# A change to a kernel

A Trainium2 kernel in raw Bass. Each change is traced through the code before it is run; then its result is given, and at the end why.

## The inputs

From the reference program:

~~~python
D_MODEL = 1024
BATCH = 1
SEQ = 512
DEPTH = 1
MEM_LEN = 256
HEAD_DIM = 64
NSA_HEADS = 16
NSA_KV_GROUPS = 4
NSA_HPG = NSA_HEADS // NSA_KV_GROUPS
CMP_LEN = 32
CMP_STRIDE = 16
CMP_HIDDEN = 256
SEL_BLOCK = 64
SEL_TOPK = 8
WINDOW = 512
Q_BLOCK = 128
ROPE_THETA = 500000.0
ROPE_DIM = HEAD_DIM // 4
RNN_WIDTH = D_MODEL
RNN_BLOCKS = 16
RNN_BLOCK_DIM = RNN_WIDTH // RNN_BLOCKS
CONV_WIDTH = 4
RGLRU_C = 8.0
XATTN_HEADS = 4
XATTN_WIDTH = XATTN_HEADS * HEAD_DIM
D_FF = 4 * D_MODEL
N_BRANCHES = 3
RMS_EPS = 1e-6
NSA_Q = NSA_HEADS * HEAD_DIM
NSA_KV = NSA_KV_GROUPS * HEAD_DIM
NSA_GATES = NSA_HEADS * 3
IN_WIDTHS = (NSA_Q, NSA_KV, NSA_KV, NSA_KV, NSA_KV, NSA_KV, NSA_KV, NSA_GATES,
             RNN_WIDTH, RNN_WIDTH, XATTN_WIDTH, N_BRANCHES * D_MODEL)
D_IN = sum(IN_WIDTHS)
DEPTH_2 = 2
SSM_WIDTH = 512
SSM_GROUP = 16
SSM_GROUPS = SSM_WIDTH // SSM_GROUP
SSM_STATE = 64
LOG_DT_MIN = math.log(1e-3)
LOG_DT_MAX = math.log(1e-1)
ATTN_HEADS = 8
D_FF_2 = 2816
def setup_inputs(seed=0):
    out = dict(first_inputs(seed))
    for name, value in second_inputs(seed + 1).items():
        if name != "x":
            out[name + "_2"] = value
    return out
def setup_inputs(seed=0):
    import zlib
    import numpy as np
    out = dict(_drawn_inputs(seed))
    spreads = {}
    factors = {'g_mix': 7.248,
     'cmp_pos_k': 8.0,
     'cmp_pos_v': 28.111,
     'b_rg_a': 8.0,
     'b_rg_i': 8.0,
     'g_mem': 8.0,
     'g_mlp': 2.957,
     'g_final': 2.69,
     'mod_b_2': 2.959,
     'norm_pre_2': 4.381,
     'norm_post_2': 5.799,
     'ssm_a_re_2': 64.0,
     'ssm_a_im_2': 12.371,
     'ssm_log_dt_2': 17.417,
     'ssm_b_re_2': 22.168,
     'ssm_b_im_2': 27.854,
     'ssm_c_re_2': 24.095,
     'ssm_c_im_2': 24.708}
    for name, (base, spread) in spreads.items():
        noise = np.random.default_rng([zlib.crc32(name.encode()), seed]).standard_normal(out[name].shape)
        drawn = base * np.exp(spread * noise) if base else spread * noise
        out[name] = __import__('jax').numpy.asarray(drawn.astype(out[name].dtype))
    for name, factor in factors.items():
        out[name] = (out[name] * factor).astype(out[name].dtype)
    return out
~~~

## The kernel

This version passes the check below. Parts that the changes do not touch are left out, as marked.

~~~python
import itertools
import math
from contextlib import ExitStack
import numpy as np
import concourse.bass as bass
from concourse import mybir
F32 = mybir.dt.float32
F32R = mybir.dt.float32r
BF16 = mybir.dt.bfloat16
ALU = mybir.AluOpType
ACT = mybir.ActivationFunctionType
AX = mybir.AxisListType
NEG = -1e30
EPS = 1e-6
SC = 0.125
# ... lines 16 to 21 left out
    at = 0
# ... lines 23 to 29 left out
NPR = _cols(PR, [("g_mix", 8), ("g_mlp", 8), ("g_final", 8), ("g_mem", 8), ("conv_w", 32), ("conv_b", 8),
                 ("b_a", 8), ("b_i", 8), ("lam", 8), ("mod_b", 144), ("npre", 48), ("npost", 48), ("c", 8),
                 ("fb", 16), ("are", 64), ("aim", 64), ("ldt", 64), ("pos_k", 16), ("pos_v", 16)])
class Done:
    def __init__(self, tag, sem, marks):
        self.tag, self.sem, self.n, self.marks = tag, sem, 0, marks
    def up(self, *names):
        self.n += 1
        for x in names:
            self.marks[x] = (self.tag, self.n)
        return self.sem, 1
# ... lines 41 to 43 left out
    def now(self):
        return self.sem, self.n
# ... lines 46 to 50 left out
        self.m = min(w, 128)
        self.cols = kts * w
SSM_STEPS = [("u", 0)] * 12 + [("h", 0)] + [("f", 0)] * 3 + [
# ... lines 54 to 59 stand in the diff
    S = []
    def add(name, srcs, kts, w, **kw):
        S.append(Stage(name, srcs, kts, w, **kw))
# ... lines 63 to 71 left out
    add("mk", [A["w_mk"]], 8, 256, raw=True, n=256)
# ... lines 73 to 99 left out
    before = None
    for st in S:
        st.b = [b + g for g in range(len(st.srcs))]
        b += len(st.srcs)
        st.o = []
        st.split = []
        st.ahead = []
# ... lines 107 to 112 left out
        st.first = not st.raw and (before is None or before.raw)
        before = st
    for st, nx in zip(S, S[1:] + [None]):
        for g in range(len(st.srcs)):
            more = (st, g + 1) if g + 1 < len(st.srcs) else (nx, 0) if nx is not None and not nx.raw else None
            st.ahead.append(None if st.raw else more)
    return {st.name: st for st in S}, S
def program(nc, A, out, marks_in):
    marks = {}
    ctx = ExitStack()
    with ctx:
        def sb(name, shape, dt=F32):
            return ctx.enter_context(nc.sbuf_tensor(name, shape, dt))
        def sem(name):
            return ctx.enter_context(nc.semaphore(name))
        TE, AC, DV, PO = [Done(x, sem(f"{x}_done"), marks) for x in ("pe", "act", "dve", "pool")]
        dones = {d.tag: d for d in (TE, AC, DV, PO)}
        def at(*name):
            if marks_in is None:
                return TE.sem, 1
            tag, n = marks_in[name]
            return dones[tag].sem, n
        cf = sb("cf", [128, NCF])
        cb_ = sb("cb", [128, NCB], BF16)
        pr = sb("pr", [128, NPR])
        hT = sb("hT", [128, 8, 512])
        XH = sb("XH", [128, 8, 512], F32R)
# ... lines 140 to 150 stand in the diff
        st = sb("st", [128, 80])
        with nc.sbuf_tensor("HH", [128, 8, 512], F32R) as HH, nc.sbuf_tensor("HL", [128, 8, 512], F32R) as HL, \
                nc.sbuf_tensor("YT", [128, 8, 512], F32) as YT:
            pass
        with nc.sbuf_tensor("lower", [128, 4096], F32), nc.sbuf_tensor("GH", [128, 4, 512], F32R) as GH, \
                nc.sbuf_tensor("GL", [128, 4, 512], F32R) as GL:
            pass
        BIG = sb("BIG", [128, 16384])
        banks = [ctx.enter_context(nc.psum_tensor(f"pb{i}", [128, 512], F32)) for i in range(8)]
        w_landed = [sem(f"w_landed{i}") for i in range(3)]
        mod_landed = [sem(f"mod_landed{i}") for i in range(2)]
        const_landed, x_landed, w2_landed, rg_landed, mem_landed, xo_landed = [sem(n) for n in (
# ... lines 163 to 170 stand in the diff
            o, n = CF[name]
            return cf[0:rows, o + a:o + (n if b is None else b)]
        def cbf(name, a=0, b=None, rows=128):
            o, n = CB[name]
            return cb_[0:rows, o + a:o + (n if b is None else b)]
        def p(name, i=0, n=1, rows=128):
            o, _ = PR[name]
            return pr[0:rows, o + i:o + i + n]
        def big(at_, *shape):
            n = math.prod(shape)
            v = BIG[:, at_:at_ + n]
            if len(shape) == 2:
                return v.rearrange("p (a b) -> p a b", a=shape[0])
            return v
        def last_mm(name):
            return at("mm", st_of[name].o[-1][-1])
        qT = big(0, 8, 512)
        ksd = big(4096, 4, 512)
        kwd = big(6144, 4, 512)
        V = big(8192, 4, 512)
        yrnn = big(10240, 8, 512)
        kvd = [big(10240, 4, 512), big(12288, 4, 512)]
        kcT = big(14336 + 256, 124)
        Vc = big(14336 + 384, 4, 64)
        gate = big(14336 + 640, 4, 48)
        hcmp = [big(14336 + 832, 2, 124), big(14336 + 1080, 2, 124)]
        w2s = [big(14336 + 1328, 2, 128), big(14336 + 1584, 2, 64)]
        PcTs = [big(14336 + 832 + 512 * i, 512) for i in range(2)]
        PcS = big(14336 + 1856, 124)
        qx = cf[:, CF["ropeC"][0]:CF["ropeC"][0] + 1024].rearrange("p (a b) -> p a b", a=2)
        XP = [big(4096 + 516 * i, 516) for i in range(2)]
        wrg = big(14336, 2048).rearrange("p (a k n) -> p a k n", a=2, k=8)
        memT = big(6144, 8, 256)
        wxo = big(14336, 4, 512)
        kx = big(5376, 2, 256)
        Vx = big(8192, 2, 256)
        ox = big(8704, 2, 512)
        yx = big(4096, 8, 512)
        ym = yrnn
        csil = cols[:, 0:8]
        sp4, u1, u2, u3, nsp8 = [cols[:, 16 + 8 * i:24 + 8 * i] for i in range(5)]
        def newc(i, n=8):
            return cols[:, 64 + i:64 + i + n]
# ... lines 214 to 228 stand in the diff
        craw = wt
        dmask, ksb, mt2 = mreg[:, 0:512], mreg[:, 512:1024], mreg[:, 1024:2048]
        free0 = CF["ropeC"][0]
        Rr, Ri, Rs = [cf[:, free0 + 288 * i:free0 + 288 * i + 288].rearrange("p (g k) -> p g k", g=32) for i in range(3)]
# ... lines 233 to 238 stand in the diff
            eng.wait_ge(lag_stored, 16 * 8 * (l + 1))
            for x in answer_stored:
                eng.wait_ge(x, 16 * 2 * (l + 1))
        def nsa_unit(n):
# ... lines 243 to 245 left out
            b0 = 64 * (h % 2)
            w = 128 * (i + 1)
            ql = qT[b0:b0 + 64, h // 2, i * 128:(i + 1) * 128]
            br = [(ql, ksd[b0:b0 + 64, g, 0:w], w, True, False, lambda kb: V[:, kb, g * 64:(g + 1) * 64]),
                  (ql, kwd[b0:b0 + 64, g, 0:w], w, True, True, lambda kb: V[:, kb, 256 + g * 64:256 + (g + 1) * 64])]
            return dict(i=i, br=br, b0=b0, dst=ql, gates=gate[:, i, 3 * h + 1:3 * h + 3],
                        extra=(Vc[0:31, g, :], PcTs[n4 % 2][0:31, j * 128:(j + 1) * 128], n4))
        def cross_unit(n):
            h, i = n // 4, n % 4
            b0 = 64 * (h % 2)
# ... lines 256 to 268 stand in the diff
            for d in dones.values():
                if d is not own and (marks_in is None or marks_in[("bar", i, d.tag)][1] > 0):
                    eng.wait_ge(*at("bar", i, d.tag))
# ... lines 272 to 275 left out
        def _(sp):
            sp.dma_start(cf[:, :], A["cf"]).then_inc(const_landed, 16)
            sp.dma_start(BIG[:, 0:NCB], A["cb"]).then_inc(const_landed, 16)
            sp.dma_start(pr[:, :], A["pr"]).then_inc(const_landed, 16)
# ... lines 280 to 309 left out
            for s, g in blocks:
                ahead(s.b[g])
                if s.name == "qx":
# ... lines 313 to 317 left out
                    sp.dma_start(big(14336, 2048), A["w_rg"]).then_inc(rg_landed, 16)
# ... lines 319 to 330 left out
        def _(pe):
# ... lines 332 to 351 left out
            def wide_gemm(s, xh, xl, xw):
                tiles = s.o[0] + s.o[1]
                for t, half in ((0, 0), (1, 0), (0, 1), (1, 1), (2, 1), (3, 1), (2, 0), (3, 0)):
# ... lines 355 to 361 left out
                    for k in range(4):
# ... lines 363 to 365 left out
                        cs, dst, fin = slice(512 * k, 512 * k + 512), banks[o % 2][:, :], not first and k == 3
# ... lines 367 to 380 left out
            def gemm(s, xh, xl=None, xw=None):
# ... lines 382 to 385 left out
                for g, b in enumerate(s.b):
# ... lines 387 to 392 left out
                    for t, o in enumerate(s.o[g]):
                        if o >= 2:
                            pe.wait_ge(*at("ev", o - 2))
                        for k in range(kts):
# ... lines 397 to 399 left out
                            if s.tok:
                                dst, cs = banks[o % 2][:, 0:w], slice(k * w, (k + 1) * w)
# ... lines 402 to 408 left out
                            else:
                                dst, cs = banks[o % 2][0:s.m, 0:n], slice(k * w + t * 128, k * w + t * 128 + s.m)
# ... lines 411 to 423 left out
            def run(s, xh, xl=None, xw=None, after=None):
                for whole in gemm(s, xh, xl, xw):
                    if whole:
                        if after is not None:
                            after()
                        tick()
# ... lines 430 to 459 left out
                                                p_tile(n, j)[:, kb * 128:(kb + 1) * 128], c("ident"))
                    x.then_inc(*TE.up(("turn", kind, n, j)))
            def values(kind, n, u):
                b0 = u["b0"]
# ... lines 464 to 478 left out
            def attend(kind, units, between=None, job=None):
                for n, u in enumerate(units):
                    if between is not None:
                        between(n)
                    scores(kind, n, u)
                    if n >= 2:
                        values(kind, n - 2, units[n - 2])
                    if n >= 1:
                        turn(kind, n - 1, units[n - 1])
                    tick()
                    if job is not None:
                        next(job, None)
                n = len(units)
                values(kind, n - 2, units[n - 2])
                turn(kind, n - 1, units[n - 1])
                values(kind, n - 1, units[n - 1])
# ... lines 495 to 548 left out
            def cmp_scores(n):
# ... lines 550 to 554 left out
                for j in (0, 2, 1, 3):
                    h = 4 * g + j
                    b0 = 64 * (h % 2)
# ... lines 558 to 571 left out
                    x = nc.tensor.transpose(banks[2][0:31, j * 128:(j + 1) * 128], PcS[:, j * 31:(j + 1) * 31], c("ident"))
# ... lines 573 to 588 left out
            def gates(j):
# ... lines 590 to 666 left out
            def ffn(l, f):
# ... lines 668 to 670 left out
                extra = ssm_build(l) if f == 0 else iter(())
# ... lines 672 to 692 left out
            def turn_u(l, ft):
                pe.wait_ge(*at("ev", st_of[("u", l)].o[1][1]))
                if ft > 0:
                    pe.wait_ge(*at("u8", l, ft - 1))
                if ft == 0:
                    pe.wait_ge(perm_landed, 16)
# ... lines 699 to 703 left out
                x.then_inc(*TE.up(("ssm_a", l, ft)))
# ... lines 705 to 732 left out
            def turn_y(l, ft):
                for half in range(2):
                    pe.wait_ge(*at("ty", l, ft, half))
                if ft > 0:
                    pe.wait_ge(*at("gy", l, ft - 1))
# ... lines 738 to 743 stand in the diff
                pre(r)
                jobs = {"u": gemm(st_of[("u", l)], XH, XL, xw(r)), "f": gemm(st_of[("f", l)], XH, XL),
                        "v": gemm(st_of[("mv", l)], XH, XL)}
                for what, ft in SSM_STEPS:
                    if what in jobs:
                        next(jobs[what])
                    elif what == "a":
                        turn_u(l, ft)
                    elif what == "b":
                        drive(l, ft)
                    elif what == "c":
                        answer(l, ft)
                    elif what == "d":
                        turn_y(l, ft)
                tiles = itertools.count()
                def turn_f():
                    tile = next(tiles)
                    if tile == 0:
                        pe.wait_ge(*at("f_in", l))
                        for t in range(4):
                            x = nc.tensor.transpose(banks[4][:, 8 * t:8 * t + 8], tmps[6][0:8, t * 128:(t + 1) * 128],
                                                    c("ident")[0:8, 0:8])
                        x.then_inc(*TE.up(("f_out", l)))
                    if tile == 8:
                        pe.wait_ge(*at("log_f", l))
                        for t in range(4):
# ... lines 770 to 782 stand in the diff
                post(r)
                ffn(l, 1)
        @block.scalar
        def _(act):
# ... lines 787 to 791 left out
            act.wait_ge(*AC.now())
            actf(u1, u1, ACT.Exp, scale=-1.0).then_inc(*AC.up(("lam_exp",)))
            def hi(s, g):
# ... lines 795 to 798 left out
                actf(whl[i % 2][0][:, 0:s.cols], wslots[b % 3][:, 0:s.cols], ACT.Copy).then_inc(*AC.up(("hi", b)))
            def evict(s, fn, ahead=True):
# ... lines 801 to 811 left out
            def run(s, fn):
                for _ in evict(s, fn):
                    pass
# ... lines 815 to 823 left out
            def root(r, n, bank=3, done=None):
                act.wait_ge(*(done or at("sq_mm", r, 7)))
                actf(rcol[:, 0:n // 128], banks[bank][:, 0:n // 128], ACT.Sqrt, bias=c("eps")).then_inc(*AC.up(("root", r)))
                act.wait_ge(*at("spread", r))
                act.wait_ge(*at("rst_old", r))
                actf(rst[:, 0:n], banks[4][:, 0:n], ACT.Copy).then_inc(*AC.up(("rst", r)))
            def high(r, k, x, dst, *free):
                for f in free:
                    act.wait_ge(*f)
                actf(dst[:, k, :], x, ACT.Copy).then_inc(*AC.up(("xh", r, k)))
# ... lines 834 to 838 left out
            def copy_to(dst):
                def fn(j, o, bank):
                    act.wait_ge(*at("mm", o))
                    actf(dst(j), bank[:, 0:dst(j).shape[-1]], ACT.Copy).then_inc(*AC.up(("ev", o)))
# ... lines 843 to 848 left out
            def rope_in(first, scale):
                def fn(j, o, bank):
                    r = first + j
                    act.wait_ge(*at("mm", o))
                    if r >= 2:
                        act.wait_ge(*at("rope_out", r - 2))
                    actf(tmps[2 * (r % 2)][:, :], bank[:, :], ACT.Copy, scale=scale).then_inc(
                        *AC.up(("ev", o), ("rope_in", r)))
# ... lines 857 to 880 left out
            def soft(kind, n, u):
# ... lines 882 to 884 left out
                for j, (ql, kr, w, masked, pad, vf) in enumerate(u["br"]):
# ... lines 886 to 888 left out
                    actf(p_tile(n, j)[:, 0:w], banks[3 + j][:, 0:w], ACT.Exp, bias=base[:, j:j + 1],
                         accum_out=base[:, 4 + j:5 + j]).then_inc(*AC.up(("exp", kind, n, j)))
# ... lines 891 to 902 left out
            def attend(kind, units, between=None, job=None):
                for n, u in enumerate(units):
                    if between is not None:
                        between(n)
                    soft(kind, n, u)
                    if n >= 2:
                        result(kind, n - 2, units[n - 2])
                    if n >= 1:
                        turned(kind, n - 1, units[n - 1])
                    if job is not None:
                        next(job, None)
                n = len(units)
                result(kind, n - 2, units[n - 2])
                turned(kind, n - 1, units[n - 1])
                result(kind, n - 1, units[n - 1])
# ... lines 918 to 1109 left out
            def ffn(l, f, before):
# ... lines 1111 to 1113 left out
                extra = ssm_build(l) if f == 0 else iter(())
# ... lines 1115 to 1137 left out
            for l in range(2):
# ... lines 1139 to 1141 left out
                def u_out(at_, o, bank):
# ... lines 1143 to 1145 left out
                    actf(ut[:, :, at_, :], bank[:, :].rearrange("p (g n) -> p g n", g=32), ACT.Copy).then_inc(*AC.up(("ev", o)))
                def f_out(j, o, bank):
                    act.wait_ge(*at("mm", o))
                    actf(tmps[6][0:8, :], bank[0:8, :], ACT.Copy).then_inc(*AC.up(("ev", o), ("f_in", l)))
                jobs = {"u": evict(st_of[("u", l)], u_out), "f": evict(st_of[("f", l)], f_out),
                        "v": evict(st_of[("mv", l)], copy_to(lambda j: Vt[:, j, :]), ahead=False)}
                for what, ft in SSM_STEPS:
                    if what in jobs:
                        next(jobs[what])
                    elif what == "a":
                        act.wait_ge(*at("ssm_a", l, ft))
                        actf(U8[:, ft, :], banks[2][:, :], ACT.Copy).then_inc(*AC.up(("u8", l, ft)))
# ... lines 1158 to 1161 left out
                    elif what == "c":
                        for half in range(2):
# ... lines 1164 to 1166 left out
                            actf(ty[:, :, 64 * half:64 * half + 64].rearrange("p j (g n) -> p j g n", g=4),
                                 banks[5 + half][0:64, :].rearrange("p (g j n) -> p j g n", g=4, j=8), ACT.Copy).then_inc(
                                *AC.up(("ty", l, ft, half)))
                    elif what == "d":
                        gy = tmps[4 + ft % 2]
                        act.wait_ge(*at("ssm_d", l, ft))
                        if ft >= 2:
                            act.wait_ge(*at("gl", l, "y", ft - 2))
                        actf(gy[:, :].rearrange("p (c j) -> p c j", j=8), banks[7][:, :].rearrange("p (j c) -> p c j", j=8),
                             ACT.Gelu_apprx_tanh).then_inc(*AC.up(("gy", l, ft)))
                        act.wait_ge(*AC.now())
                        actf(GH[:, ft, :], gy[:, :], ACT.Copy).then_inc(*AC.up(("gh", l, "y", ft)))
                def glu_out(at_, o, bank):
                    j = 2 * (at_ // 4) + at_ % 2
                    act.wait_ge(*at("mm", o))
                    if at_ % 4 < 2:
                        if j >= 2:
                            act.wait_ge(*at("glu", l, j - 2))
                        actf(tmps[j % 2][:, :], bank[:, :], ACT.Copy).then_inc(*AC.up(("ev", o)))
                    else:
                        actf(ya[:, j, :], bank[:, :], ACT.Sigmoid).then_inc(*AC.up(("ev", o), ("glu_gate", l, j)))
                tiles = 0
                for whole in evict(st_of[("glu", l)], glu_out, ahead=False):
                    tiles += whole
                    if whole and tiles == 3:
                        act.wait_ge(*at("f_x", l))
# ... lines 1193 to 1215 stand in the diff
                    if at_ >= 4:
                        act.wait_ge(*at("gated2", l, at_ - 4))
                    actf(tmps[at_ % 4][:, :], bank[:, :], ACT.Sigmoid).then_inc(*AC.up(("ev", o), ("mg_gate", l, at_)))
# ... lines 1219 to 1222 left out
                def mo_out(j, o, bank):
                    act.wait_ge(*at("mm", o))
                    actf(Y[:, j, :], bank[:, :], ACT.Copy).then_inc(*AC.up(("ev", o)))
                    y_square(r, j, AC.now())
# ... lines 1227 to 1230 left out
        def _(dve):
            v = nc.vector
            tt, ts, stt = v.tensor_tensor, v.tensor_scalar, v.scalar_tensor_tensor
# ... lines 1234 to 1237 left out
            def own():
                dve.wait_ge(*DV.now())
            def log1p_tail(o, a, b, d):
                ts(b, a, 2.0, None, ALU.add).then_inc(*DV.up())
# ... lines 1242 to 1248 left out
                ts(o, b, 1.0 / 15, 1.0 / 13, ALU.mult, ALU.add).then_inc(*DV.up())
                for i in (11, 9, 7, 5, 3, 1):
# ... lines 1251 to 1253 left out
                    ts(o, d, 1.0 / i, None, ALU.add).then_inc(*DV.up())
# ... lines 1255 to 1257 left out
                ts(o, o, 2.0, None, ALU.mult).then_inc(*DV.up())
# ... lines 1259 to 1261 left out
            ts(u1, p("lam", 0, 8), -1.0, 0.0, ALU.mult, ALU.max).then_inc(*DV.up())
# ... lines 1263 to 1288 left out
            def lo(s, g):
                b, i = s.b[g], s.split[g]
                dve.wait_ge(*at("hi", b))
                h, low = whl[i % 2]
# ... lines 1293 to 1307 left out
            def run(s, fn=None):
                for whole in evict(s, fn):
                    if whole:
                        tick()
# ... lines 1312 to 1335 left out
            def k_out(r):
                rope(r, 512, r % 2, c("ropeS"))
                dst = (ksd, kwd)[r // 2]
# ... lines 1339 to 1395 left out
            def scale(kind, n, u):
# ... lines 1397 to 1417 left out
            def attend(kind, units, between=None, job=None):
                for n, u in enumerate(units):
                    if between is not None:
                        between(n)
                    top(kind, n, u)
                    if n >= 1 and len(u["br"]) > 1:
                        turned(kind, n - 1, units[n - 1])
                    scale(kind, n, u)
                    tick()
                    if job is not None:
                        next(job, None)
                if len(u["br"]) > 1:
                    turned(kind, n, u)
# ... lines 1431 to 1547 left out
            def pre(r):
# ... lines 1549 to 1556 left out
                def low(k):
# ... lines 1558 to 1567 left out
            def post(r, res):
# ... lines 1569 to 1575 left out
                def pair(k):
# ... lines 1577 to 1590 left out
            def ssm_build(l):
# ... lines 1592 to 1703 left out
                X, Z = g32(craw[:, 0:512]), g32(craw[:, 512:1024])
# ... lines 1705 to 1806 left out
            def ffn(l, f):
# ... lines 1808 to 1810 left out
                extra = ssm_build(l) if f == 0 else iter(())
# ... lines 1812 to 1831 left out
            for l in range(2):
# ... lines 1833 to 1838 left out
                for what, ft in SSM_STEPS:
# ... lines 1840 to 1845 left out
                    elif what == "b":
# ... lines 1847 to 1865 left out
                            dve.wait_ge(*at("ssm_zero", l))
                        old = [x.rearrange("p (g c) -> p g c", g=8) for x in (S8[ft % 2], R[0], R[2])]
# ... lines 1868 to 1873 stand in the diff
                       p("fb", 8 * l, 8).unsqueeze(1).to_broadcast([128, 4, 8]), ALU.add).then_inc(*DV.up(("f_x", l)))
                    yield
                    yield
                    dve.wait_ge(*at("f_exp", l))
                    log1p_tail(newc(128, 32), newc(32, 32), newc(64, 32), newc(96, 32))
                    yield
                    stt(out=fx, in0=fx, scalar=0.0, in1=newc(128, 32), op0=ALU.min, op1=ALU.subtract).then_inc(
# ... lines 1881 to 1883 left out
                    dve.wait_ge(*at("f_turn", l))
                    own()
# ... lines 1886 to 1911 stand in the diff
                        j = at_ // 2
                        dve.wait_ge(*at("mg_gate", l, at_))
# ... lines 1914 to 1920 left out
        def _(pool):
            gp = nc.gpsimd
            tt = gp.tensor_tensor
            pool.wait_ge(const_landed, 48)
            def own():
                pool.wait_ge(*PO.now())
            def low(r, k, x, *free):
# ... lines 1928 to 1930 left out
                tt(XL[:, k, :], x, XH[:, k, :].bitcast(F32), ALU.subtract).then_inc(*PO.up(("xl", r, k)))
            def rope_c(r, n, t, C):
# ... lines 1933 to 1935 left out
                tt(tmps[t + 1][:, 0:n], tmps[t][:, 0:n], C, ALU.mult).then_inc(*PO.up(("rope_c", r)))
# ... lines 1937 to 1940 left out
            barrier(PO, pool, "proj")
            rope_c("kc", 124, 0, c("cmpC"))
            barrier(PO, pool, "cmp")
            for n in range(64):
# ... lines 1945 to 1947 left out
                gp.tensor_scalar(p_tile(n, 1)[:, 0:w], p_tile(n, 1)[:, 0:w], st[:, 16 * (n % 4) + 13:16 * (n % 4) + 14], None,
                                 ALU.mult).then_inc(*PO.up(("scaled", "nsa", n, 1)))
            barrier(PO, pool, "nsa")
            for j in range(8):
# ... lines 1952 to 1954 left out
                tt(t2[:, :], t2[:, :], tmps[j % 2][:, :], ALU.mult).then_inc(*PO.up())
                own()
                pool.wait_ge(*at("mult", j))
                tt(t2[:, :], t2[:, :], t1[:, :], ALU.mult).then_inc(*PO.up(("gx", j)))
# ... lines 1959 to 1993 left out
            barrier(PO, pool, "mlp")
            barrier(PO, pool, "final")
            def post(r):
                for k in (0, 2, 4, 6):
                    pool.wait_ge(*at("y_scaled", r, k))
                    tt(hT[:, k, :], hT[:, k, :], Y[:, k, :], ALU.add).then_inc(*PO.up(("h_new", r, k)))
# ... lines 2000 to 2014 left out
            for l in range(2):
# ... lines 2016 to 2020 left out
                for i in range(2):
                    gp.memset(S8[i].rearrange("p (g c) -> p g c", g=8)[:, :, 0:1], 0.0).then_inc(*PO.up(("ssm_zero", l)))
                for ft in range(4):
                    rt = rtab[:, ft, :].rearrange("p (g c) -> p g c", g=8)
                    gp.tensor_copy(rt[:, :, 1:64], r8[:, 8 * ft:8 * ft + 8].unsqueeze(2).to_broadcast([128, 8, 63])).then_inc(
                        *PO.up())
                    gp.memset(rt[:, :, 0:1], 0.0).then_inc(*PO.up())
                own()
                for what, ft in SSM_STEPS:
                    if what == "b":
                        R = [tmps[k][:, :] for k in range(4)]
                        pool.wait_ge(*at("rotated", l, ft, 0))
                        tt(R[0], R[0], R[1], ALU.add).then_inc(*PO.up(("turned", l, ft, 0)))
                        pool.wait_ge(*at("rotated", l, ft, 1))
                        tt(R[2], R[2], R[3], ALU.subtract).then_inc(*PO.up(("turned", l, ft, 1)))
                    elif what == "d":
                        pool.wait_ge(*at("gh", l, "y", ft))
                        tt(GL[:, ft, :], tmps[4 + ft % 2][:, :], GH[:, ft, :].bitcast(F32), ALU.subtract).then_inc(
                            *PO.up(("gl", l, "y", ft)))
# ... lines 2040 to 2053 stand in the diff
                        *PO.up(("gated2", l, 2 * j + 1)))
                    own()
                    pool.wait_ge(*at("gated2", l, 2 * j))
                    tt(mg[:, j, :], ya[:, j, :], yb[:, j, :], ALU.add).then_inc(*PO.up(("mg", l, j)))
                for k in range(8):
                    low(("mg", l), k, mg[:, k, :])
# ... lines 2060 to 2062 left out
            PO.note(("bar", "end", "pool"))
    return marks
def _consts():
# ... lines 2066 to 2069 left out
    put("ident", np.eye(128))
# ... lines 2071 to 2080 left out
        S = np.zeros((128, len(pos)), np.float32)
# ... lines 2082 to 2086 left out
    C, S = rope(np.arange(512))
    put("ropeC", C)
    put("ropeS", S)
    C, S = rope(np.arange(NCMP) * 16 + 31)
# ... lines 2091 to 2123 left out
def _layout(I):
# ... lines 2125 to 2127 left out
    pr = np.zeros((128, NPR), np.float32)
# ... lines 2129 to 2167 left out
    k2 = f("w_cmp_k2")[0].reshape(2, 128, 64).transpose(1, 0, 2)
# ... lines 2169 to 2176 left out
    mk = f("w_mem_kv")[0]
# ... lines 2178 to 2189 left out
    S = lambda fn: np.stack([fn(l) for l in range(2)])
# ... lines 2191 to 2229 left out
~~~

## The check

Each version is built for the chip and then run in the instruction-level simulator with its race detector on. The run must end, and the outputs must be finite and agree with the reference within bounds. A version can fail by a data race, a semaphore race, a deadlock, NaN or inf, wrong values, a read of memory that it has not written, or a refusal by the build. The simulator fills memory that was never written with NaN and refuses most reads of bytes that still belong to an earlier tile. The race detector takes semaphore waits and drains, with what follows from them, as order. Queue order serves between TensorE's matmuls and transposes, except in the row-tile case below; on another engine it does not order a compute instruction's write after an earlier compute instruction's read, whatever the distance. It also counts as data races, when nothing orders them, two engines on one PSUM bank and 32-partition quadrant, reads included; two matmuls from different row tiles of one tiling mode into one bank and quadrant; and two Pool instructions in which different Q7 cores both read or both write the same 16 partitions, the cores being counted from each operand's start partition. A wait on an engine's compute instruction covers its earlier compute instructions. Most reads of SBUF or PSUM bytes last written under another tensor's name are refused, padding included.

## Change 1, to the kernel above

~~~diff
--- before.py
+++ after.py
@@ -54,6 +54,8 @@
     ("a", 0), ("a", 1), ("b", 0), ("v", 0), ("v", 0), ("b", 1), ("v", 0), ("a", 2), ("v", 0), ("v", 0), ("c", 0), ("v", 0),
     ("b", 2), ("v", 0), ("d", 0), ("c", 1), ("v", 0), ("a", 3), ("b", 3), ("v", 0), ("d", 1), ("v", 0), ("v", 0), ("c", 2),
     ("d", 2), ("g", 0), ("c", 3), ("v", 0), ("d", 3)]
+FOX_STEPS = [("s", m) for m in range(8)] + [("f", 0)] + [("s", m) for m in range(8, 12)] + [("r", 0)] + [
+    ("s", m) for m in range(12, 16)] + [("f", 1)] + [("t", n) for n in range(3)] + [("r", 1)] + [("t", n) for n in range(3, 18)]
 SSM_LOADS = [("si", 0), ("si", 1), "v", ("so", 0), ("si", 2), ("si", 3), ("so", 1), ("so", 2), ("so", 3)]
 BUILD_A, BUILD_K, BUILD_B, BUILD_T = 16, 33, 34, 45
 def plan(A, ssm_in, ssm_out):
@@ -140,11 +142,16 @@
         XL = sb("XL", [128, 8, 512], F32R)
         wslots = [sb(f"w{i}", [128, 2048]) for i in range(3)]
         whl = [(sb(f"wh{i}", [128, 2048], F32R), sb(f"wl{i}", [128, 2048], F32R)) for i in range(2)]
+        with nc.sbuf_tensor("rows0", [128, 512], F32R) as rows0, nc.sbuf_tensor("rows1", [128, 512], F32R) as rows1, \
+                nc.sbuf_tensor("pick", [128, 8, 128], F32R) as pick:
+            pass
         mreg = sb("mreg", [128, 2304])
         mslots = [mreg[:, 768 * i:768 * i + 768] for i in range(2)]
         macc = mreg[:, 1536:2304]
         modc = [sb(f"modc{i}", [128, 24]) for i in range(6)]
         tmps = [sb(f"tmp{i}", [128, 512]) for i in range(7)]
+        with nc.sbuf_tensor("crow", [128, 512], F32R) as crow:
+            pass
         rst = sb("rst", [128, 512])
         rcol = sb("rcol", [128, 4])
         cols = sb("cols", [128, 400])
@@ -163,8 +170,8 @@
             "const_landed", "x_landed", "w2_landed", "rg_landed", "mem_landed", "xo_landed")]
         zero_stored, drive_stored, lag_stored = [sem(n) for n in ("zero_stored", "drive_stored", "lag_stored")]
         answer_stored = [sem(f"answer_stored{i}") for i in range(2)]
-        perm_landed, ssm_landed, forget_landed, out_landed = [sem(n) for n in (
-            "perm_landed", "ssm_landed", "forget_landed", "out_landed")]
+        perm_landed, ssm_landed, out_landed = [sem(n) for n in (
+            "perm_landed", "ssm_landed", "out_landed")]
         ssm_in, ssm_out = [nc.dram_tensor(n, (2, 4, 128, 2048), F32, kind="Internal").ap() for n in ("ssm_in", "ssm_out")]
         st_of, stages = plan(A, ssm_in, ssm_out)
         def c(name, a=0, b=None, rows=128):
@@ -214,15 +221,14 @@
         Y = YT[:, :, :]
         Vt = big(0, 4, 512)
         rtab = big(2048, 4, 512)
-        qA = big(8192, 8, 512)
-        kA = big(4096, 8, 512)
+        q2 = big(8192, 4, 512)
+        k2 = big(10240, 4, 512)
         U8 = big(8192, 4, 512)
         S8 = [big(10240 + 512 * i, 512) for i in range(2)]
         ty = BIG[0:64, 11264:12288].rearrange("p (j n) -> p j n", j=8)
         cosT, sinT = big(12288, 2048), big(14336, 2048)
         ut = mreg[:, 0:2048].rearrange("p (g t n) -> p g t n", g=32, t=4)
         ya = big(12288, 8, 512)
-        ao = big(2048, 4, 512)
         yb = big(8192, 8, 512)
         mg = big(4096, 8, 512)
         braw, wt, ccat, cx, mt1 = big(12288, 1024), big(13312, 1024), big(14336, 512), big(14848, 512), big(15360, 1024)
@@ -233,6 +239,11 @@
         krp, kip, skr, ski = [cf[:, free0 + 864 + 32 * i:free0 + 896 + 32 * i] for i in range(4)]
         perm = cf[:, free0 + 992:free0 + 1120]
         r8 = newc(176, 32)
+        rows = [rows0, rows1]
+        ncol, sh, lns = newc(32, 32), newc(64, 32), newc(96, 32)
+        nmx, sums = st[:, 0:32], st[:, 32:64]
+        def stat(pr, i, par):
+            return 16 * (pr // 2) + 4 * i + 2 * (pr % 2) + par
         def ssm_stored(eng, l):
             eng.wait_ge(zero_stored, 16 * 7 * (l + 1))
             eng.wait_ge(drive_stored, 16 * 4 * (l + 1))
@@ -256,13 +267,6 @@
             br = [(qx[b0:b0 + 64, h // 2, i * 128:(i + 1) * 128], kx[b0:b0 + 64, h // 2, :], 256, False, False,
                    lambda kb: Vx[:, kb, h * 64:(h + 1) * 64])]
             return dict(i=i, br=br, b0=b0, dst=ox[b0:b0 + 64, h // 2, i * 128:(i + 1) * 128], gates=None, extra=None)
-        def fox_unit(n):
-            i, h = n // 8, n % 8
-            b0 = 64 * (h % 2)
-            w = 128 * (i + 1)
-            br = [(qA[0:66, h, i * 128:(i + 1) * 128], kA[0:66, h, 0:w], w, True, False,
-                   lambda kb: Vt[:, kb, h * 64:(h + 1) * 64])]
-            return dict(i=i, br=br, b0=b0, dst=ao[b0:b0 + 64, h // 2, i * 128:(i + 1) * 128], gates=None, extra=None)
         def barrier(own, eng, i):
             own.note(("bar", i, own.tag))
             eng.wait_ge(*own.now())
@@ -738,6 +742,61 @@
                 for j in range(8):
                     x = nc.tensor.transpose(banks[7][:, j * 64:(j + 1) * 64], ty[:, 7 - j, :], c("ident")[0:64, 0:64])
                 x.then_inc(*TE.up(("ssm_d", l, ft)))
+            def row_scores(l, m):
+                pr, i = m // 4, m % 4
+                w = 128 * (i + 1)
+                if i == 0:
+                    pe.wait_ge(*at("ev", st_of[("mq", l)].o[pr // 2][pr % 2]))
+                    pe.wait_ge(*at("ev", st_of[("mk", l)].o[pr // 2][pr % 2]))
+                if m == 0:
+                    pe.wait_ge(*at("crow", l))
+                    pe.wait_ge(*at("ncol", l))
+                pair = [banks[2 + 2 * (m % 3) + par] for par in range(2)]
+                if m >= 3:
+                    pe.wait_ge(*at("row_sum", l, m - 3, 1))
+                for par in range(2):
+                    mm(pair[par][:, 0:w], q2[64 * par:64 * par + 64, pr, i * 128:(i + 1) * 128],
+                       k2[64 * par:64 * par + 64, pr, 0:w], start=True, stop=False)
+                for par in range(2):
+                    mm(pair[par][:, 0:w], pick[64 * par:64 * par + 40, 2 * pr + par, :], crow[64 * par:64 * par + 40, 0:w],
+                       start=False, stop=False)
+                for par in range(2):
+                    mm(pair[par][:, w - 128:w], cbf("ident"), cbf("causal"), start=False, stop=True).then_inc(
+                        *TE.up(("row_scores", l, m, par)))
+            def turn_rows(l, half):
+                pe.wait_ge(*at("shift", l, half))
+                for i in range(4):
+                    x = nc.tensor.transpose(banks[half][0:4, i * 128:(i + 1) * 128],
+                                            sh[:, 16 * half + 4 * i:16 * half + 4 * i + 4], c("ident"))
+                x.then_inc(*TE.up(("rows_turn", l, half)))
+            def key_scores(l, n):
+                pr, kb = n // 4, n % 4
+                q0 = 128 * kb
+                pair = [banks[2 + 2 * (n % 3) + par] for par in range(2)]
+                if kb == 0 and pr % 2 == 0:
+                    pe.wait_ge(*at("rows_low", l, pr // 2))
+                pe.wait_ge(*(at("weights", l, n - 3, 1) if n >= 3 else at("row_sum", l, (15, 13, 14)[n], 1)))
+                for par in range(2):
+                    mm(pair[par][:, q0:512], k2[64 * par:64 * par + 64, pr, q0:q0 + 128], q2[64 * par:64 * par + 64, pr, q0:512],
+                       start=True, stop=False)
+                for par in range(2):
+                    mm(pair[par][:, q0:512], pick[64 * par:64 * par + 40, 2 * (pr % 2) + par, :],
+                       rows[pr // 2][64 * par:64 * par + 40, q0:512], start=False, stop=False)
+                for par in range(2):
+                    mm(pair[par][:, q0:q0 + 128], cbf("causal"), cbf("ident"), start=False, stop=True).then_inc(
+                        *TE.up(("key_scores", l, n, par)))
+            def key_values(l, n):
+                pr, kb = n // 4, n % 4
+                if n == 4:
+                    pe.wait_ge(*at("rows_low", l, 1))
+                if kb == 0 and pr >= 2:
+                    pe.wait_ge(*at("gl", l, "a", pr - 2))
+                pe.wait_ge(*at("weights", l, n, 1))
+                for par in range(2):
+                    h = 2 * pr + par
+                    x = mm(banks[pr % 2][64 * par:64 * par + 64, 128 * kb:512], Vt[:, kb, h * 64:h * 64 + 64],
+                           tmps[2 * (n % 2) + par][:, 128 * kb:512], start=kb == 0, stop=kb == 3)
+                x.then_inc(*TE.up(("key_values", l, n)))
             for l in range(2):
                 ffn(l, 0)
                 r = (l, 1)
@@ -770,13 +829,23 @@
                             x = nc.tensor.transpose(banks[3][0:8, t * 128:(t + 1) * 128], newc(8 * t, 8), c("ident"))
                         x.then_inc(*TE.up(("f_turn", l)))
                 run(st_of[("glu", l)], GH, GL, lambda k: at("gl", l, "y", k), turn_f)
-                barrier(TE, pe, ("glu", l))
                 run(st_of[("mq", l)], XH, XL)
+                pe.wait_ge(*at("cum", l))
+                for t in range(4):
+                    x = nc.tensor.transpose(banks[4][:, 8 * t:8 * t + 8], tmps[6][0:8, t * 128:(t + 1) * 128],
+                                            c("ident")[0:8, 0:8])
+                x.then_inc(*TE.up(("cum_turn", l)))
                 run(st_of[("mk", l)], XH, XL)
-                pe.wait_ge(forget_landed, 16 * 16 * (l + 1))
-                barrier(TE, pe, ("qkv", l))
-                attend(("fox", l), [fox_unit(n) for n in range(32)])
-                barrier(TE, pe, ("fox", l))
+                for what, n in FOX_STEPS:
+                    if what == "s":
+                        row_scores(l, n)
+                    elif what == "r":
+                        turn_rows(l, n)
+                    elif what == "t":
+                        if n < 16:
+                            key_scores(l, n)
+                        if 1 <= n < 17:
+                            key_values(l, n - 1)
                 run(st_of[("ao", l)], GH, GL, lambda k: at("gl", l, "a", k))
                 run(st_of[("mg", l)], XH, XL)
                 run(st_of[("mo", l)], XH, XL, xw(("mg", l)))
@@ -1193,23 +1262,54 @@
                         actf(newc(32, 32), newc(0, 32), ACT.Abs).then_inc(*AC.up())
                         act.wait_ge(*AC.now())
                         actf(newc(32, 32), newc(32, 32), ACT.Exp, scale=-1.0).then_inc(*AC.up(("f_exp", l)))
-                barrier(AC, act, ("glu", l))
-                act.wait_ge(*at("aug_ones", l))
-                for h in range(8):
-                    act.dma_start(qA[65:66, h, :], tmps[5][h:h + 1, :]).then_inc(forget_landed, 16)
-                    act.dma_start(kA[64:65, h, :], tmps[6][h:h + 1, :]).then_inc(forget_landed, 16)
-                def half(dst, scale):
+                def copy_scaled(dst, scale):
                     def fn(j, o, bank):
                         act.wait_ge(*at("mm", o))
-                        actf(dst[0:64, 2 * j, :], bank[0:64, :], ACT.Copy, scale=scale).then_inc(*AC.up(("half", o)))
+                        actf(dst[:, j, :], bank[:, :], ACT.Copy, scale=scale).then_inc(*AC.up(("ev", o)))
                     return fn
-                run(st_of[("mq", l)], half(qA, SC))
-                run(st_of[("mk", l)], half(kA, 1.0))
-                barrier(AC, act, ("qkv", l))
-                attend(("fox", l), [fox_unit(n) for n in range(32)])
-                barrier(AC, act, ("fox", l))
-                for k in range(4):
-                    actf(GH[:, k, :], ao[:, k, :], ACT.Copy).then_inc(*AC.up(("gh", l, "a", k)))
+                run(st_of[("mq", l)], copy_scaled(q2, SC))
+                act.wait_ge(*at("cum", l))
+                for par in range(2):
+                    actf(crow[64 * par:64 * par + 8, :], tmps[6][0:8, :], ACT.Copy).then_inc(*AC.up(("crow_high", l, par)))
+                act.wait_ge(*at("cum_turn", l))
+                actf(ncol, banks[4][:, 0:32], ACT.Copy).then_inc(*AC.up(("ncol", l)))
+                run(st_of[("mk", l)], copy_scaled(k2, 1.0))
+                for what, n in FOX_STEPS:
+                    if what == "s":
+                        pr, i = n // 4, n % 4
+                        w = 128 * (i + 1)
+                        for par in range(2):
+                            x = stat(pr, i, par)
+                            act.wait_ge(*at("row_max", l, n, par))
+                            if n > 0:
+                                act.wait_ge(*at("row_sum", l, n - 1, par))
+                            actf(tmps[4 + par][:, 0:w], banks[2 + 2 * (n % 3) + par][:, 0:w], ACT.Exp, bias=nmx[:, x:x + 1],
+                                 accum_out=sums[:, x:x + 1]).then_inc(*AC.up(("row_sum", l, n, par)))
+                    elif what == "f":
+                        act.wait_ge(*AC.now())
+                        actf(lns[:, 16 * n:16 * n + 16], sums[:, 16 * n:16 * n + 16], ACT.Ln).then_inc(*AC.up(("ln", l, n)))
+                    elif what == "r":
+                        act.wait_ge(*at("rows_turn", l, n))
+                        for par in range(2):
+                            actf(rows[n][64 * par:64 * par + 4, :], banks[n][0:4, :], ACT.Copy).then_inc(
+                                *AC.up(("rows_high", l, n, par)))
+                    elif what == "t":
+                        if n < 16:
+                            pr, kb = n // 4, n % 4
+                            q0 = 128 * kb
+                            for par in range(2):
+                                act.wait_ge(*at("key_scores", l, n, par))
+                                if n == 0:
+                                    act.wait_ge(*at("glu", l, 7))
+                                if n >= 2:
+                                    act.wait_ge(*at("key_values", l, n - 2))
+                                x = 8 * kb + 2 * pr + par
+                                actf(tmps[2 * (n % 2) + par][:, q0:512], banks[2 + 2 * (n % 3) + par][:, q0:512], ACT.Exp,
+                                     bias=ncol[:, x:x + 1]).then_inc(*AC.up(("weights", l, n, par)))
+                        if n >= 5 and n % 4 == 1:
+                            pr = n // 4 - 1
+                            act.wait_ge(*at("key_values", l, 4 * pr + 3))
+                            actf(GH[:, pr, :], banks[pr % 2][:, :], ACT.Copy).then_inc(*AC.up(("gh", l, "a", pr)))
                 run(st_of[("ao", l)], copy_to(lambda j: yb[:, j, :]))
                 def mg_out(at_, o, bank):
                     act.wait_ge(*at("mm", o))
@@ -1868,6 +1968,14 @@
                         tt(old[0][:, :, 1:64], old[1][:, :, 0:63], old[2][:, :, 0:63], ALU.subtract).then_inc(
                             *DV.up(("ssm_s", l, ft)))
                 def forget_steps():
+                    dve.wait_ge(*at("ssm_a", l, 3))
+                    for low in (0, 64):
+                        tt(pick[low:low + 40, :, :], c("ident")[low:low + 40, low:low + 8].unsqueeze(2).to_broadcast([40, 8, 128]),
+                           c("ident")[low:low + 40, low + 32:low + 40].unsqueeze(2).to_broadcast([40, 8, 128]), ALU.add).then_inc(
+                            *DV.up())
+                    for x in (rows0, rows1, crow):
+                        ts(x[0:104, :].rearrange("p (a b) -> p a b", a=4), c("ident")[0:104, :].unsqueeze(1).to_broadcast(
+                            [104, 4, 128]), 0.0, None, ALU.mult).then_inc(*DV.up(("rows_zero", l)))
                     yield
                     dve.wait_ge(*at("f_out", l))
                     tt(fx.rearrange("p (a b) -> p a b", a=4), banks[4][:, 0:32].rearrange("p (a b) -> p a b", a=4),
@@ -1886,26 +1994,42 @@
                     v.tensor_tensor_scan(tmps[5][0:8, :], c("one", rows=8).to_broadcast([8, 512]), banks[3][0:8, :], 0.0,
                                          ALU.mult, ALU.add).then_inc(*DV.up())
                     own()
-                    ts(tmps[6][0:8, :], tmps[5][0:8, :], -1.0, None, ALU.mult).then_inc(*DV.up())
+                    ts(tmps[6][0:8, :], tmps[5][0:8, :], -1.0, None, ALU.mult).then_inc(*DV.up(("cum", l)))
                     yield
                 steps = forget_steps()
                 for whole in evict(st_of[("glu", l)], None, ahead=False):
                     if whole:
                         next(steps, None)
-                barrier(DV, dve, ("glu", l))
-                def half(dst, scale):
-                    def fn(j, o, bank):
-                        dve.wait_ge(*at("half", o))
-                        ts(dst[0:64, 2 * j + 1, :], bank[64:128, :], scale, None, ALU.mult).then_inc(*DV.up(("ev", o)))
-                    return fn
-                run(st_of[("mq", l)], half(qA, SC))
-                run(st_of[("mk", l)], half(kA, 1.0))
-                barrier(DV, dve, ("qkv", l))
-                attend(("fox", l), [fox_unit(n) for n in range(32)])
-                barrier(DV, dve, ("fox", l))
-                for k in (0, 2):
-                    dve.wait_ge(*at("gh", l, "a", k))
-                    tt(GL[:, k, :], ao[:, k, :], GH[:, k, :].bitcast(F32), ALU.subtract).then_inc(*DV.up(("gl", l, "a", k)))
+                run(st_of[("mq", l)])
+                dve.wait_ge(*at("crow_high", l, 1))
+                for par in range(2):
+                    tt(crow[64 * par + 32:64 * par + 40, :], tmps[6][0:8, :], crow[0:8, :].bitcast(F32),
+                       ALU.subtract).then_inc(*DV.up(("crow", l)))
+                run(st_of[("mk", l)])
+                for what, n in FOX_STEPS:
+                    if what == "s":
+                        pr, i = n // 4, n % 4
+                        w = 128 * (i + 1)
+                        for par in range(2):
+                            x = stat(pr, i, par)
+                            dve.wait_ge(*at("row_scores", l, n, par))
+                            v.tensor_reduce(nmx[:, x:x + 1], banks[2 + 2 * (n % 3) + par][:, 0:w], AX.X, ALU.max,
+                                            negate=True).then_inc(*DV.up(("row_max", l, n, par)))
+                    elif what == "f":
+                        dve.wait_ge(*at("ln", l, n))
+                        own()
+                        tt(sh[:, 16 * n:16 * n + 16], nmx[:, 16 * n:16 * n + 16], lns[:, 16 * n:16 * n + 16],
+                           ALU.subtract).then_inc(*DV.up(("shift", l, n)))
+                    elif what == "r":
+                        dve.wait_ge(*at("rows_high", l, n, 1))
+                        for par in range(2):
+                            tt(rows[n][64 * par + 32:64 * par + 36, :], banks[n][0:4, :], rows[n][0:4, :].bitcast(F32),
+                               ALU.subtract).then_inc(*DV.up(("rows_low", l, n)))
+                    elif what == "t" and n >= 5 and n % 4 == 1:
+                        pr = n // 4 - 1
+                        dve.wait_ge(*at("gh", l, "a", pr))
+                        tt(GL[:, pr, :], banks[pr % 2][:, :], GH[:, pr, :].bitcast(F32), ALU.subtract).then_inc(
+                            *DV.up(("gl", l, "a", pr)))
                 run(st_of[("ao", l)])
                 def mg_out(at_, o, bank):
                     if at_ % 2 == 0:
@@ -2040,14 +2164,6 @@
                 for j in range(8):
                     pool.wait_ge(*at("glu_gate", l, j))
                     tt(ya[:, j, :], ya[:, j, :], tmps[j % 2][:, :], ALU.mult).then_inc(*PO.up(("glu", l, j)))
-                barrier(PO, pool, ("glu", l))
-                gp.memset(qA[64:66, :, :], 1.0).then_inc(*PO.up())
-                gp.memset(kA[64:66, :, :], 1.0).then_inc(*PO.up(("aug_ones", l)))
-                barrier(PO, pool, ("qkv", l))
-                barrier(PO, pool, ("fox", l))
-                for k in (1, 3):
-                    pool.wait_ge(*at("gh", l, "a", k))
-                    tt(GL[:, k, :], ao[:, k, :], GH[:, k, :].bitcast(F32), ALU.subtract).then_inc(*PO.up(("gl", l, "a", k)))
                 for j in range(8):
                     pool.wait_ge(*at("mg_gate", l, 2 * j + 1))
                     tt(yb[:, j, :], yb[:, j, :], tmps[(2 * j + 1) % 4][:, :], ALU.mult).then_inc(
~~~

### Trace

1. The hunks in order.
 - `FOX_STEPS`: 16 `s`, 2 `f`, 2 `r`, 18 `t`.
 - `rows0`, `rows1`, `pick` share `mreg` columns 0:2048; `crow` shares `rst`.
 - `forget_landed` goes.
 - `qA`, `kA`, `ao` become `q2` (BIG 8192:10240) and `k2` (10240:12288).
 - `ncol`, `sh`, `lns`, `nmx`, `sums` are new views, `stat` a new function; `fox_unit` goes.
 - PE: `row_scores`, `turn_rows`, `key_scores`, `key_values`, `cum_turn`; three barriers go.
 - ACT: `copy_scaled`, `crow_high`, `ncol`, then Exp, Ln, rows, weights and GH.
 - DVE: `pick` and zeroing, mark `cum`, `crow` low, maxima, shifts, rows low, all GL.
 - Pool: memsets, barriers and its share of GL go.

2. Are the shared bytes written under their new names first? `pick` is 8*128 = 1024 columns, after 512 + 512, so it ends at 2048, inside `mreg`'s 2304. It is written on partitions 0:40 and 64:104, exactly those the matmuls read. `x[0:104, :]` zeroes `rows0`, `rows1` and `crow`. Rows 8:32 of each block are therefore defined, as are 36:40 of the rows tensors. No new read precedes its own write.

3. Could that first write race with `ut` or `rst`? `dve.wait_ge(*at("ssm_a", l, 3))` follows the last `turn_u`, the printed reader of `ut`. `rst` serves the normalisation before `u`; the u matmuls take the finished XH and XL, and `ssm_a` comes after them. ACT's later `rst` copy comes after its weights waits, hence after every `row_scores`. The SP loads into `mreg` and the contents of `tick` are left out, so those lines cannot be followed here.

4. Is the selection right? `pick[low+r, j]` is one for r = j or r = 32 + j. `crow` has -cum rounded at 0:8 and the remainder at 32:40; the second half repeats at 64 and 96. With `pick[..., 2*pr+par, :]` each query row receives -cum of head 2pr+par along keys. Outputs start at 32 or 96 for 8 partitions, while both SBUF inputs start at 0. The same-quadrant condition for two SBUF inputs in the Trainium skill's VectorE page is met.

5. Statistics by hand. m=0: `stat(0,0,0)=0`. m=7 (pr 1, i 3), par 1: 12+2+1=15. So `("f",0)` after m=7 has columns 0:16 complete. m=15, par 1: 16+12+3=31. `turn_rows(0)` transposes four-column slices; row 2*(pr%2)+par is the head within the half, matching `pick` in `key_scores`. The score becomes qk + (-max - ln sum), and `ncol` column 8*kb+2*pr+par adds -cum of the key. That is the normalised softmax exponent, at most about zero. The mask is `causal` with `ident` for rows and swapped for keys, which is the transpose. Values hold.

6. PSUM banks. Row scores m=0,1,2 take banks 2/3, 4/5, 6/7; m=3 waits `row_sum` 0, par 1. ACT reaches that after its par 0 Exp and after both DVE maxima. Key n=0 takes 2/3, last used by m=15; n=1 takes 4/5, m=13; n=2 takes 6/7, m=14: the tuple (15,13,14) fits. n=3 waits `weights` 0. The even row tile always writes the even bank of the pair and the odd one the odd bank, so no two half-row tiles meet in one bank. Bank 4's `cum_turn` is read for `ncol`, waited for at m=0, ahead of m=1.

7. Banks 0 and 1. `turn_rows(0)` comes before PE has waited on `ev` for mk pair 3. Is that tile possibly still being evicted? PE waits `shift` 0, DVE waited `ln` 0, and ACT issued `ln` after all of `run(mk)`; completion of that instruction covers the earlier evictions. Closed. `key_values(0)` in bank 0 follows `rows_low` 0; n=4 in bank 1 waits `rows_low` 1. n=8 waits `gl` 0, which DVE does at t=5 after ACT's `gh` 0 read, so ACT and DVE do not share the bank at once. n=12 waits `gl` 1 from t=9.

8. Accumulation: `start=kb == 0` covers 512 columns on a 64-partition half. The Trainium skill's PSUM page gives the clearing as bank by written quadrants, so par 0 clears quadrants 0 and 1 and par 1 clears 2 and 3. Neither loses the other's sum. kb=3 adds columns 384:512 only, and the causal shape needs no more.

9. Deadlock? At t=0 PE scores 0 and ACT weighs 0. At t=2 PE issues scores 2 and values 1; ACT weights 2 waits values 0, issued at t=1. ACT t=5 needs values 3, issued at PE t=4. ACT t=17 needs values 15, issued at t=16. `r,1` needs `shift` 1, whose Ln and maxima precede t=0. Earlier: ACT waits `cum`, DVE finishes it inside glu, PE waits it after mq; DVE's `crow_high` wait needs only ACT past mq. No cycle. The removed `half` marks are replaced by ACT's `ev`, which PE waits on.

10. Removed barriers, SBUF. `q2` covers U8 and `k2` covers S8 and `ty`. The printed readers are the PE steps before mq, and the ACT copies follow the mq and mk matmuls. `kA` used to cover GH and GL; now the GH copy waits `key_values`, after glu on PE. Does ACT overwrite `tmps[0..1]` while Pool multiplies glu? `if n == 0: act.wait_ge(*at("glu", l, 7))` closes that, and carries order to DVE's later multiply of `ya` through `mg_gate`. Reuse at n≥2 waits `key_values` n-2; mg's writes to tmps 0..3 follow values 15.

11. Small operands. Exp scratch `tmps[4+par]` at n=0: tmps[5] was read before `cum`, tmps[4] by Pool before glu's matmuls; both precede ACT here. `lns` and `sh` share log1p scratch, finished before `cum`. ACT reads `ncol` at weights 0 after `key_scores`, and PE had waited `ncol`. Ln waits `AC.now()`; DVE calls `own()` before subtracting. Each DVE tensor operation with PSUM has one PSUM input. Pool gains no instruction.

12. Weighing: no printed line leaves an unordered access or a cycle. The riskiest new access is the weights Exp over tmps 0..3 after the glu barrier's removal, closed by the `glu` 7 wait and the `key_values` waits. Residual doubt lies in hidden SP waits and ticks around `mreg`. The forecast is that the run ends with values in bounds.

Verdict before the run: it passes the check (chance of passing: 77 in 100).

### Result

The version failed with a data race.

~~~text
PsumBankConflict: PSUM bank conflict (core 0): PE WRITE(pb0) and the earlier DVE READ(pb0) both use PSUM bank 0, partitions 0-31, and nothing orders them: the earlier instruction is DVE instruction #1687 and engine PE is only synchronized with DVE instructions through #1686.
Prior Instruction I-26401 : DVE TensorTensor wait:S[act_done]>=1022 out=[dt.float32r@GL_set+1024:[[2048, 128], [1, 512]]] in=[dt.float32@pb0_set:[[512, 128], [1, 512]], dt.float32@GH_set+1024:[[2048, 128], [1, 512]]] op=AluOpType.subtract  update:S[dve_done]++1
Current Instruction I-10236 :  PE Matmult wait:S[dve_done]>=1685 out=[dt.float32@pb0_set:[[512, 128], [1, 512]]] in=[dt.float32r@GH_set:[[2048, 128], [1, 512]], dt.float32r@wh0_set:[[2048, 128], [1, 128]]] start_tensor_calc=True stop_tensor_calc=False tile_size=(128, 128) tile_position=(0, 0) 
~~~

## Trying a fix

The message sets PE's write of `pb0`, which waits for `dve_done` 1685, against DVE instruction #1687, whose output `GL_set+1024` is `GL[:, 2, :]`, 1024 being 2*512. Its inputs are `banks[pr % 2]` with pr = 2, so bank 0, and `GH`. The DVE marks `("gl", l, "a", 0)` to 2 are 1685 to 1687. PE knows 1686 from `key_values` n = 12. The `ao` matmul with k = 0 waits only for 1685, then starts a tile in bank 0. The tile's wait for `ev` o-2 names an eviction of `mk`. The change set this off by having DVE read `banks[pr % 2]` where it read `ao` in SBUF. Bank 1 has the same gap for pr = 3. A repair must hold the first `ao` matmul until both banks are read; one wait for gl 3 covers ACT's reads too, through `gh`.

~~~diff
--- before.py
+++ after.py
@@ -847,4 +847,5 @@
                         if 1 <= n < 17:
                             key_values(l, n - 1)
+                pe.wait_ge(*at("gl", l, "a", 3))
                 run(st_of[("ao", l)], GH, GL, lambda k: at("gl", l, "a", k))
                 run(st_of[("mg", l)], XH, XL)
~~~

The wait covers DVE's reads for pr 0 to 3, and each of those follows ACT's read of the same bank, so banks 0 and 1 are free before `ao`. No cycle arises: DVE's last GL needs `gh` 3, which needs `key_values` 15, already issued by PE. No bytes or marks are added. The risk is a fault hidden behind this one, likeliest around `mreg`, whose loads stand in left-out lines. Passing is the likelier outcome. Chance of passing: 79 in 100.

The patched version passed the check.

The run confirms that the wait for `gl` 3 closes the reported pair; the patched version was not run on a chip. It cures the fault. "Bank 1 has the same gap for pr = 3" holds only where the first `ao` tile of a layer is odd. The message shows the reported one in bank 0, and there bank 1 likely comes behind that tile's k = 3 wait for `gl` 3; the lines of `gemm` that place the per-k waits are left out. On that reading the reported tile's first matmul need not be held until both banks are read: for it a wait for `gl` 2 would suffice, and the wait for `gl` 3 also orders k = 0 to 2 after the last subtraction; where the first `ao` tile is odd, the wait for `gl` 3 is needed.

## Why change 1 failed

The rule that decides the case is that two engines may not use one PSUM bank and 32-partition quadrant unordered. The check states it, and so does the Trainium skill's PSUM page. Before the change `barrier(TE, pe, ("fox", l))` stood ahead of `ao`, and the GL subtractions read `ao` in SBUF. That page reports status 1004 and damaged reads on overlap, so a chip is exposed; whether the timing overlaps is not run.

The trace in hindsight. Step 7 stopped too early. It followed banks 0 and 1 through "n=12 waits `gl` 1 from t=9" and never asked who takes them after pr = 2 and pr = 3. No step visited `run(st_of[("ao", l)], GH, GL, lambda k: at("gl", l, "a", k))` as a bank writer, so the entry to `ao` was assumed free.

The printed code showed where to look: `gemm` takes `banks[o % 2]` for its first tile, so the parity of that tile decides which late read is open, pr = 2 in bank 0 or pr = 3 in bank 1. The message settles it for the reported tile alone: that tile is in bank 0, and the open read is that of pr = 2.

Step 12 is therefore false in saying that no printed line leaves an unordered access, and it ranked the weights Exp over tmps as the main risk. Its doubt about `mreg` was not what failed.

To carry over. When a phase borrows PSUM banks that a generic gemm rotates through, and the barrier after it goes, check the gemm's first write to each bank against the phase's last reader on every engine. An eviction mark of tile o - 2 does not cover that reader, and a per-k operand wait covers it only once its k is reached.
